# Building the U1/U3 weight sums with accumulating DMAs on the GpSimd queue, with double-buffered sum storage and a new completion semaphore

A Trainium2 kernel in raw Bass, reviewed for correctness before it was run.

## The reference

~~~python
import math
import jax, jax.numpy as jnp
from jax import lax
import numpy as np
D_MODEL = 2048
BATCH = 1
SEQ = 256
DEPTH = 1
CHUNK = 64
HEAD_DIM = 64
T5_HEADS = 16
A_HEADS = T5_HEADS
A_KV_HEADS = 2
A_WINDOW_CHUNKS = 2
A_WIDTH = A_HEADS * HEAD_DIM
B_HEADS = T5_HEADS
B_WIDTH = B_HEADS * HEAD_DIM
B_LATENT = 256
IDX_HEADS = 8
IDX_DIM = 64
TOPK_MAX = 256
B_QBLOCK = 128
C_HEADS = 16
C_WIDTH = C_HEADS * HEAD_DIM
C_PREV_CHUNKS = 8
C_REL_MAX = 256
C_REL_SIZE = CHUNK + C_REL_MAX
T5_PAST_BUCKETS = 24
T5_FUT_BUCKETS = 8
T5_BUCKETS = T5_PAST_BUCKETS + T5_FUT_BUCKETS
T5_PAST_EXACT = 12
T5_FUT_EXACT = 4
T5_MAX_DIST = 128
RMS_EPS = 1e-6
NEG = -1e30
PROJ_SIZES = (
    A_WIDTH, A_KV_HEADS * HEAD_DIM, A_KV_HEADS * HEAD_DIM, A_WIDTH,
    B_WIDTH, B_LATENT, IDX_HEADS * IDX_DIM, IDX_DIM, IDX_HEADS, B_WIDTH,
    C_WIDTH, C_WIDTH, C_WIDTH, C_WIDTH,
    D_MODEL, D_MODEL, D_MODEL,
)
PROJ_COLS = sum(PROJ_SIZES)
kernel_name = "hybrid_chunk_causal_swa_dsa_chunkattn"
def _rmsnorm(x, g):
    xf = x.astype(jnp.float32)
    y = xf * lax.rsqrt(jnp.mean(xf * xf, axis=-1, keepdims=True) + RMS_EPS)
    return (y * g.astype(jnp.float32)).astype(x.dtype)
def _split_cols(p):
    offs = np.cumsum(PROJ_SIZES)[:-1].tolist()
    return jnp.split(p, offs, axis=-1)
def _log_bucket(d, n, exact, max_dist):
    d = jnp.maximum(d, 0)
    df = jnp.maximum(d, 1).astype(jnp.float32)
    large = exact + (jnp.log(df / exact) / math.log(max_dist / exact) * (n - exact)).astype(jnp.int32)
    return jnp.where(d < exact, d, jnp.minimum(large, n - 1))
def _t5_bucket(rel):
    past = _log_bucket(-rel, T5_PAST_BUCKETS, T5_PAST_EXACT, T5_MAX_DIST)
    fut = T5_PAST_BUCKETS + _log_bucket(rel - 1, T5_FUT_BUCKETS, T5_FUT_EXACT, CHUNK)
    return jnp.where(rel > 0, fut, past)
def _band_chunks(t):
    parts = []
    for j in range(A_WINDOW_CHUNKS - 1, 0, -1):
        parts.append(jnp.pad(t[:, :-j], ((0, 0), (j, 0)) + ((0, 0),) * (t.ndim - 2)))
    parts.append(t)
    return jnp.concatenate(parts, axis=2)
def _mixer_a(q, k, v, sink, t5_bias):
    b, s = q.shape[:2]
    nc = s // CHUNK
    grp = A_HEADS // A_KV_HEADS
    w = A_WINDOW_CHUNKS * CHUNK
    q = q.reshape(b, nc, CHUNK, A_KV_HEADS, grp, HEAD_DIM)
    kb = _band_chunks(k.reshape(b, nc, CHUNK, A_KV_HEADS, HEAD_DIM))
    vb = _band_chunks(v.reshape(b, nc, CHUNK, A_KV_HEADS, HEAD_DIM))
    logits = jnp.einsum("bnqgrd,bnkgd->bngrqk", q, kb).astype(jnp.float32) * HEAD_DIM ** -0.5
    qi = jnp.arange(CHUNK, dtype=jnp.int32)
    key_off = jnp.arange(w, dtype=jnp.int32) - (A_WINDOW_CHUNKS - 1) * CHUNK
    rel = key_off[None, :] - qi[:, None]
    bias = t5_bias[:, _t5_bucket(rel)].astype(jnp.float32).reshape(A_KV_HEADS, grp, CHUNK, w)
    valid = (jnp.arange(nc, dtype=jnp.int32)[:, None] * CHUNK + key_off[None, :]) >= 0
    logits = jnp.where(valid[None, :, None, None, None, :], logits + bias, NEG)
    sink_l = sink.astype(jnp.float32).reshape(A_KV_HEADS, grp)[None, None, :, :, None, None]
    m = jnp.maximum(jnp.max(logits, axis=-1, keepdims=True), sink_l)
    p = jnp.exp(logits - m)
    probs = p / (jnp.sum(p, axis=-1, keepdims=True) + jnp.exp(sink_l - m))
    out = jnp.einsum("bngrqk,bnkgd->bnqgrd", probs.astype(vb.dtype), vb)
    return out.reshape(b, s, A_WIDTH)
def _mixer_b(q, ckv, iq, ik, iw, w_uk, w_uv, t5_bias):
    b, s = q.shape[:2]
    nb = s // B_QBLOCK
    k_sel = min(TOPK_MAX, s // 4)
    qs = q.reshape(b, nb, B_QBLOCK, B_HEADS, HEAD_DIM).swapaxes(0, 1)
    iqs = iq.reshape(b, nb, B_QBLOCK, IDX_HEADS, IDX_DIM).swapaxes(0, 1)
    iws = iw.reshape(b, nb, B_QBLOCK, IDX_HEADS).swapaxes(0, 1)
    tpos = jnp.arange(s, dtype=jnp.int32).reshape(nb, B_QBLOCK)
    key_chunk = jnp.arange(s, dtype=jnp.int32) // CHUNK
    def block(args):
        qb, iqb, iwb, tb = args
        rel_h = jax.nn.relu(jnp.einsum("bqhd,bsd->bqhs", iqb, ik).astype(jnp.float32) * IDX_DIM ** -0.5)
        score = jnp.einsum("bqh,bqhs->bqs", iwb.astype(jnp.float32), rel_h) * IDX_HEADS ** -0.5
        adm = key_chunk[None, :] <= (tb // CHUNK)[:, None]
        score = jnp.where(adm[None], score, NEG)
        _, idx = lax.top_k(score, k_sel)
        c_sel = jax.vmap(lambda c, i: c[i])(ckv, idx)
        q_lat = jnp.einsum("bqhd,hdc->bqhc", qb, w_uk)
        logits = jnp.einsum("bqhc,bqkc->bhqk", q_lat, c_sel).astype(jnp.float32) * HEAD_DIM ** -0.5
        rel = idx - tb[None, :, None]
        bias = jnp.moveaxis(jnp.take(t5_bias, _t5_bucket(rel), axis=1), 0, 1).astype(jnp.float32)
        valid = (idx // CHUNK) <= (tb // CHUNK)[None, :, None]
        logits = jnp.where(valid[:, None], logits + bias, NEG)
        p = jax.nn.softmax(logits, axis=-1).astype(c_sel.dtype)
        o_lat = jnp.einsum("bhqk,bqkc->bqhc", p, c_sel)
        return jnp.einsum("bqhc,hcd->bqhd", o_lat, w_uv)
    out = lax.map(block, (qs, iqs, iws, tpos))
    return out.swapaxes(0, 1).reshape(b, s, B_WIDTH)
def _mixer_c(q, k, v, rel_table):
    b, s = q.shape[:2]
    nc = s // CHUNK
    pad = C_PREV_CHUNKS * CHUNK
    band = pad + CHUNK
    q = q.reshape(b, s, C_HEADS, HEAD_DIM)
    k_pad = jnp.pad(k.reshape(b, s, C_HEADS, HEAD_DIM), ((0, 0), (pad, 0), (0, 0), (0, 0)))
    v_pad = jnp.pad(v.reshape(b, s, C_HEADS, HEAD_DIM), ((0, 0), (pad, 0), (0, 0), (0, 0)))
    qi = jnp.arange(CHUNK, dtype=jnp.int32)
    ki = jnp.arange(band, dtype=jnp.int32)
    dist = pad + qi[:, None] - ki[None, :]
    bias = rel_table[:, jnp.clip(dist, -(CHUNK - 1), C_REL_MAX) + CHUNK - 1].astype(jnp.float32)
    def chunk(n):
        qn = lax.dynamic_slice_in_dim(q, n * CHUNK, CHUNK, axis=1)
        kn = lax.dynamic_slice_in_dim(k_pad, n * CHUNK, band, axis=1)
        vn = lax.dynamic_slice_in_dim(v_pad, n * CHUNK, band, axis=1)
        logits = jnp.einsum("bqhd,bkhd->bhqk", qn, kn).astype(jnp.float32) * HEAD_DIM ** -0.5 + bias
        valid = n * CHUNK - pad + ki >= 0
        logits = jnp.where(valid, logits, NEG)
        p = jax.nn.softmax(logits, axis=-1).astype(vn.dtype)
        return jnp.einsum("bhqk,bkhd->bqhd", p, vn)
    out = lax.map(chunk, jnp.arange(nc, dtype=jnp.int32))
    return jnp.moveaxis(out, 0, 1).reshape(b, s, C_WIDTH)
def setup_inputs(seed: int = 0) -> dict:
    key = jax.random.key(seed)
    ks = jax.random.split(key, 14)
    f32 = jnp.float32
    nrm = lambda k, shape, scale: jax.random.normal(k, shape, f32) * scale
    return {
        "x": nrm(ks[0], (BATCH, SEQ, D_MODEL), 1.0),
        "ln_g": 1.0 + nrm(ks[1], (DEPTH, D_MODEL), 0.02),
        "w_in": nrm(ks[2], (DEPTH, D_MODEL, PROJ_COLS), D_MODEL ** -0.5),
        "ckv_g": 1.0 + nrm(ks[3], (DEPTH, B_LATENT), 0.02),
        "w_uk": nrm(ks[4], (DEPTH, B_HEADS, HEAD_DIM, B_LATENT), B_LATENT ** -0.5),
        "w_uv": nrm(ks[5], (DEPTH, B_HEADS, B_LATENT, HEAD_DIM), B_LATENT ** -0.5),
        "sink": nrm(ks[6], (DEPTH, A_HEADS), 0.5),
        "c_rel_bias": nrm(ks[7], (DEPTH, C_HEADS, C_REL_SIZE), 0.2),
        "t5_bias": nrm(ks[8], (T5_HEADS, T5_BUCKETS), 0.2),
        "w_pa": nrm(ks[9], (DEPTH, A_WIDTH, D_MODEL), A_WIDTH ** -0.5),
        "w_pb": nrm(ks[10], (DEPTH, B_WIDTH, D_MODEL), B_WIDTH ** -0.5),
        "w_pc": nrm(ks[11], (DEPTH, C_WIDTH, D_MODEL), C_WIDTH ** -0.5),
        "w_o": nrm(ks[12], (DEPTH, D_MODEL, D_MODEL), D_MODEL ** -0.5),
        "final_g": 1.0 + nrm(ks[13], (D_MODEL,), 0.02),
    }
def reference(x, ln_g, w_in, ckv_g, w_uk, w_uv, sink, c_rel_bias, t5_bias, w_pa, w_pb, w_pc, w_o, final_g):
    for l in range(DEPTH):
        h = _rmsnorm(x, ln_g[l])
        (qa, ka, va, za, qb, ckv, iq, ik, iw, zb, qc, kc, vc, zc, ga, gb, gc) = _split_cols(h @ w_in[l])
        ckv = _rmsnorm(ckv, ckv_g[l])
        ya = _mixer_a(qa, ka, va, sink[l], t5_bias) * jax.nn.silu(za)
        yb = _mixer_b(qb, ckv, iq, ik, iw, w_uk[l], w_uv[l], t5_bias) * jax.nn.silu(zb)
        yc = _mixer_c(qc, kc, vc, c_rel_bias[l]) * jax.nn.silu(zc)
        merged = (jax.nn.sigmoid(ga) * (ya @ w_pa[l])
                  + jax.nn.sigmoid(gb) * (yb @ w_pb[l])
                  + jax.nn.sigmoid(gc) * (yc @ w_pc[l]))
        x = x + merged @ w_o[l]
    return _rmsnorm(x, final_g)
_drawn_inputs = setup_inputs
def setup_inputs(seed=0):
    import zlib
    import numpy as np
    out = dict(_drawn_inputs(seed))
    spreads = {}
    factors = {'ln_g': 5.729,
     'ckv_g': 8.0,
     'sink': 8.0,
     'c_rel_bias': 6.318,
     't5_bias': 4.189,
     'final_g': 2.779}
    for name, (base, spread) in spreads.items():
        noise = np.random.default_rng([zlib.crc32(name.encode()), seed]).standard_normal(out[name].shape)
        drawn = base * np.exp(spread * noise) if base else spread * noise
        out[name] = __import__('jax').numpy.asarray(drawn.astype(out[name].dtype))
    for name, factor in factors.items():
        out[name] = (out[name] * factor).astype(out[name].dtype)
    return out
~~~

## The kernel before

This version passed the check below.

Parts that the change does not touch are left out, as marked.

~~~python
import math
from contextlib import ExitStack
import numpy as np
import concourse.bass as bass
from concourse import mybir
from concourse.alu_op_type import AluOpType as ALU
F32 = mybir.dt.float32
F32R = mybir.dt.float32r
ACT = mybir.ActivationFunctionType
P = 128
SEQ, D = 256, 2048
NT = SEQ // P
KT = D // P
HD = 64
BW = 1024
LAT = 256
IH = 8
CH = 512
EPS, NEG = 1e-6, -1e30
TAKEN = -3e38
SROW = 3 * P
NPAIR = 24
SIZES = dict(qa=1024, ka=128, va=128, za=1024, qb=1024, ckv=256, iq=512, ik=64, iw=8, zb=1024,
             qc=1024, kc=1024, vc=1024, zc=1024, ga=2048, gb=2048, gc=2048)
COL = dict(zip(SIZES, np.cumsum([0] + list(SIZES.values())[:-1]).tolist()))
NS = 3
# ... lines 27 to 36 left out
PRODUCTS = {"11 22": ((2, 0), (4, 1)), "21 12": ((5, 0),), "U1 U3": ((1, 0), (0, 1)), "U2 U4": ((3, 0), (6, 1)),
# ... lines 38 to 40 left out
CHUNKS = ([("kvc", 0, 0), ("v", 0, 0), ("v", 0, 1), ("iq", 0, 0), ("ka", 0, 0)] + quarters("q", 0)
# ... lines 42 to 45 left out
KINDS = [k for k, _, _ in CHUNKS]
PIECES = [{"uk": 1, "uv": 1, "kvc": 8, "iq": 8, "v": 8, "g": 8, "o": 8}.get(k, 4) if k != "G" else len(group_pieces(b, u)) for k, b, u in CHUNKS]
FIRST = np.cumsum([0] + PIECES).tolist()
NPIECE = FIRST[-1]
AT = {key: c for c, key in enumerate(CHUNKS)}
END = {key: FIRST[c + 1] for key, c in AT.items()}
PART = {FIRST[c] + j: (c, j, part, i) for c, k in enumerate(KINDS) if k == "G" for j, (part, i) in enumerate(group_pieces(*CHUNKS[c][1:]))}
USES = {c: [(j, n) for j, (part, _) in enumerate(group_pieces(*CHUNKS[c][1:])) for n, _ in PRODUCTS[part]]
        for c, k in enumerate(KINDS) if k == "G"}
LAST_SUM = {c: max(j for j, n in USES[c] if n == 3) for c in USES}
SUMS = [g for g in range(NPIECE) if g in PART and PART[g][2] == "U1 U3"]
LOADED = [g for g in range(NPIECE) if g not in PART or PART[g][2][0] != "U"]
RAW_OF = {g: d for d, g in enumerate(LOADED)}
N_G = KINDS.count("G")
COPIED = ("kvc", "v", "uv")
SUMMED = ("q", "k", "uk", "ka")
KIND_OF = [k for k, n in zip(KINDS, PIECES) for _ in range(n)]
KW = 456
WIDTHS = dict(kvc=2 * KW, ka=512, uk=512)
BLOCKS = dict(iq=4, ka=1, q=2, k=2, uk=2, z=2)
LEAD = 2
IDX_AT = (3, 6)
IDX_PAIR = {4: 0, 5: 1, 7: 2, 8: 3}
RING = 4
RAWS = 6
WARM = 8
HELD = 6
# ... lines 73 to 77 left out
SLOT_G = dict(slots())
SLOT_AT = {g: i for i, g in SLOT_G.items()}
# ... lines 80 to 85 left out
NARROW_FIRST = narrow_first()
# ... lines 87 to 92 left out
def tanhs_before(c):
    return sum(4 if k == "G" else 2 * (k in "zg") for k in KINDS[:c])
def sums_of(c):
    return KINDS[:c].count("G")
def base(c):
    return 2 * ((c - sums_of(c)) % 2)
def tanhs_z(c):
    return 2 * sum(k == "z" for k in KINDS[:c])
def bucket(rel):
    f = np.float32
    def log_bucket(d, n, exact, most):
        if d < exact:
            return max(d, 0)
        x = np.log(f(d) / f(exact)) / f(math.log(most / exact)) * f(n - exact)
        return min(exact + int(x), n - 1)
    return 24 + log_bucket(rel - 1, 8, 4, 64) if rel > 0 else log_bucket(-rel, 24, 12, 128)
def hybrid_trunk(nc, x, x_t, w_s, bias, ckv_g, sink, final_g, out):
    x_v = x[0].rearrange("(t p) n -> p t n", p=P)
    out_v = out[0].rearrange("(t p) n -> p t n", p=P)
    with ExitStack() as ctx:
        def sb(name, shape, dt=F32):
            return ctx.enter_context(nc.sbuf_tensor(name, shape, dt))
        def sem(name):
            return ctx.enter_context(nc.semaphore(name))
        raw = sb("raw", [P, RAWS, 1024])
        w_hi = sb("w_hi", [P, RING, 1024], F32R)
        w_lo = sb("w_lo", [P, RING, 1024], F32R)
# ... lines 120 to 147 left out
        spare = sb("spare", [P, 1])
        neg_half = sb("neg_half", [P, NT])
        with ExitStack() as attention:
            def early_sb(name, shape):
                return attention.enter_context(nc.sbuf_tensor(name, shape, F32))
            k_b = early_sb("k_b", [P, 8, SEQ])
            v_b = early_sb("v_b", [P, NT, BW])
            silu = early_sb("silu", [P, 2, SEQ])
            kT_a = early_sb("kT_a", [P, 2, SEQ])
            v_a = early_sb("v_a", [P, NT, 2 * HD])
            scores = early_sb("scores", [P, 4, SROW])
            probsT = early_sb("probsT", [P, 4, SROW])
            bias_t = early_sb("bias_t", [P, 2, 2, SROW])
            work = early_sb("work", [P, SROW])
            causal = early_sb("causal", [P, SROW])
            chosen = early_sb("chosen", [P, SROW])
        s_hi = sb("s_hi", [P, NS, 2, 2, P], F32R)
        s_lo = sb("s_lo", [P, NS, 2, 2, P], F32R)
        usum = sb("usum", [P, 2, 1024])
        fin_g = sb("fin_g", [P, D])[:, :]
        h_hi, h_lo = hT[:, :, 0, :], hT[:, :, 1, :]
        y_hi, y_lo = ybuf[:, 0:8, :], ybuf[:, 8:16, :]
        u_hi = ybuf
        u_lo = h_lo
        ln_gT = big[:, 0:KT]
        blocks = big[:, 16:16 + 8 * BW]
        qT = [merged[:, 0:2 * BW].rearrange("p (m s) -> p m s", m=8),
              blocks[:, 0:2 * BW].rearrange("p (m s) -> p m s", m=8),
              blocks[:, 2 * BW:4 * BW].rearrange("p (m s) -> p m s", m=8)]
        kT_c = blocks[:, 4 * BW:6 * BW].rearrange("p (m s) -> p m s", m=8)
        v_c = blocks[:, 6 * BW:8 * BW].rearrange("p (t n) -> p t n", t=NT)
        x_res = blocks[:, 0:4 * BW].rearrange("p (t n) -> p t n", t=NT)
        out_rows = blocks[:, 4 * BW:8 * BW].rearrange("p (t n) -> p t n", t=NT)
        merged_v = merged[:, :].rearrange("p (t n) -> p t n", t=NT)
        ckvT = ybuf[:, 0:4, :].rearrange("p (c s) n -> p c s n", s=2)
        ckvT_hi, ckvT_lo = ckvT[:, :, 0, :], ckvT[:, :, 1, :]
        x_rows = merged[:, :].rearrange("p (t n) -> p t n", t=NT)
# ... lines 185 to 195 left out
        bank = [ctx.enter_context(nc.psum_tensor(f"bank{n}", [P, CH], F32)) for n in range(8)]
# ... lines 197 to 200 left out
        ckvg_in = sem("ckvg_in")
        raw_half = [sem(f"raw_half{j}") for j in range(2)]
        raw_in = [sem(f"raw_in{s}") for s in range(RAWS)]
        bias_in = [sem(f"bias_in{s}") for s in range(2)]
        res_in = sem("res_in")
        fing_in = sem("fing_in")
        stored = sem("stored")
        hi_half = sem("hi_half")
        lo_half = sem("lo_half")
        hi_ready = sem("hi_ready")
        lo_ready = sem("lo_ready")
        used = sem("used")
        act_evac = sem("act_evac")
        dve_evac = sem("dve_evac")
        tanh_ready = sem("tanh_ready")
        carried = sem("carried")
        z_sum = sem("z_sum")
        u_sum = sem("u_sum")
        h_summed = sem("h_summed")
        s_hi_ready = sem("s_hi_ready")
        s_lo_ready = sem("s_lo_ready")
        g_copied = sem("g_copied")
        g_comb = sem("g_comb")
        g_final = sem("g_final")
        p_mul = sem("p_mul")
        zeroed = sem("zeroed")
        ident_ready = sem("ident_ready")
        mask_ready = sem("mask_ready")
        selected = sem("selected")
        nsink_ready = sem("nsink_ready")
        warm_ready = sem("warm_ready")
        table_in = sem("table_in")
        sq_x = sem("sq_x")
        diag_ready = sem("diag_ready")
        row_ready = sem("row_ready")
        row_copied = sem("row_copied")
        uT_hi0 = sem("uT_hi0")
# ... lines 238 to 276 left out
        mT_hi = sem("mT_hi")
        mT_lo = sem("mT_lo")
        sq_ready = sem("sq_ready")
        sum_ready = sem("sum_ready")
        gained = sem("gained")
        normed = sem("normed")
        by_act = sem("by_act")
        row0_done = sem("row0_done")
        part_sum = sem("part_sum")
        part_mean = sem("part_mean")
        def halves(g):
            if g >= NPIECE - 2:
                k = 8 * (g - NPIECE + 2)
                return [ybuf[:, n:n + 4, :].rearrange("p k s -> p (k s)") for n in (k, k + 4)]
            return [w[:, g % RING, 0:width(g)] for w in (w_hi, w_lo)]
        def source(g):
            if g in RAW_OF:
                return raw[:, RAW_OF[g] % RAWS, 0:width(g)]
            return usum[:, int(PART[g][2] == "U2 U4"), :]
        def wait_source(eng, g):
            if g in RAW_OF:
                eng.wait_ge(raw_in[RAW_OF[g] % RAWS], 16 * (RAW_OF[g] // RAWS + 1))
            else:
                n = PART[g][2] == "U2 U4"
                eng.wait_ge(u_sum, 3 * SUMS.index(g - n) + (3 if n else 1))
        def gate_of(c):
            _, b, n = CHUNKS[c]
            if b == 0 and n < 2:
                return gate
            return gx.rearrange("p (t n) s -> p n t s", t=2)[:, n % 2, :, :]
        def wait(eng, s, value):
            if value > 0:
                eng.wait_ge(s, value)
        def width(g):
            if g in PART and PART[g][2] == "21 12":
                return CH
            return WIDTHS.get(KIND_OF[g], 1024)
        def k_rows(p):
            if p < 8:
                return kT_a[:, p // 4, :]
            return (k_b if p < 16 else kT_c)[:, p % 8, :]
        def v_cols(p, kt, h):
            if p < 8:
# ... lines 320 to 325 left out
        def t_of(t):
            return slice(2 * P, 3 * P) if t == 0 else slice(0, 2 * P)
        def s_of(p, t):
            return slice(HD, 2 * P) if p < 8 and t == 1 else t_of(t)
        def two(t):
            return t.rearrange("p (b s) -> p b s", b=2)
        block = ctx.enter_context(nc.Block())
        @block.sync
        def _(sp):
            def load(g):
                if g not in RAW_OF:
                    return
                d = RAW_OF[g]
                n = 1024 if g in PART else width(g)
                if d >= RAWS:
                    last = LOADED[d - RAWS]
                    sp.wait_ge(lo_ready, last + 1)
                    if last in PART and PART[last][2] in ("11 22", "21 12"):
                        sp.wait_ge(u_sum, 3 * sum(k <= last + 2 for k in SUMS))
                sp.dma_start(raw[:, d % RAWS, 0:n], w_s[d, :, 0:n]).then_inc(raw_in[d % RAWS], 16)
            def load_bias(p):
                wait(sp, biased, 4 * (p - 1))
                sp.dma_start(bias_t[:, p % 2, :, :], bias[p].rearrange("p (h n) -> p h n", h=2)
                             ).then_inc(bias_in[p % 2], 16)
            bias_at = {FIRST[AT["q", 0, 2]]: 0, FIRST[AT["q", 0, 3]]: 1}
            for p in range(2, NPAIR):
                bias_at[SLOT_G[2 * (p // 2) - 3] + 6 + p % 2] = p
            for j in range(8):
                if j > 0:
                    sp.dma_start(x_cols(2 * j, 2), x_t[:, 16 + 2 * SEQ * j:16 + 2 * SEQ * (j + 1)]
                                 ).then_inc(xT_in[j], 16)
                if j < 2:
                    sp.dma_start(raw[:, j, 0:KW], w_s[j, :, 0:KW]).then_inc(raw_half[j], 16)
                    sp.dma_start(raw[:, j, KW:2 * KW], w_s[j, :, KW:2 * KW]).then_inc(raw_in[j], 16)
                else:
                    load(j)
            sp.dma_start(ckvg, ckv_g.to_broadcast([P, LAT])).then_inc(ckvg_in, 16)
            sp.dma_start(sinks[:, 0:16], sink.to_broadcast([P, 16])).then_inc(sink_in, 16)
            for g in range(8, NPIECE):
                load(g)
                if g in (8, 9):
                    sp.dma_start(x_rows[:, g - 8, :], x_v[:, g - 8, :]).then_inc(x_in[g - 8], 16)
                if g in bias_at:
                    load_bias(bias_at[g])
                if g == FIRST[AT["P", 2, 1]]:
                    sp.wait_ge(yT_lo, 6)
                    sp.dma_start(x_res, x_v).then_inc(res_in, 16)
                    sp.dma_start(fin_g, final_g.rearrange("(a n) -> a n", a=1).to_broadcast([P, D])
                                 ).then_inc(fing_in, 16)
            for t in range(NT):
                for u, scaled, by_scalar in ((2, 1, 1), (0, 2, 1), (1, 2, 2), (3, 3, 2)):
                    cols = slice(CH * u, CH * (u + 1))
                    sp.wait_ge(normed, 3 * t + scaled)
                    sp.wait_ge(by_act, 2 * t + by_scalar)
                    sp.dma_start(out_v[:, t, cols], x_res[:, t, cols]).then_inc(stored, 16)
            sp.wait_ge(stored, 16 * 8)
        @block.gpsimd
        def _(pool):
            def rms(n, src, width, count):
                pool.wait_ge(ssq_ready, count)
                nc.gpsimd.tensor_scalar(mean_sq[:, n, :], src, 1.0 / width, EPS, ALU.mult, ALU.add
                                        ).then_inc(mean_ready, 1)
                pool.wait_ge(mean_ready, n + 1)
                nc.gpsimd.tensor_tensor(rstd[:, n, :], mean_sq[:, n, :], neg_half[:, 0:NT], ALU.pow
                                        ).then_inc(rstd_ready, 1)
            nc.gpsimd.memset(ones[:, :], 1.0).then_inc(zeroed, 1)
            nc.gpsimd.memset(ident[:, :], 0.0).then_inc(zeroed, 1)
            nc.gpsimd.memset(causal[:, :], 0.0).then_inc(zeroed, 1)
            nc.gpsimd.memset(sinks[:, 16:48], NEG).then_inc(zeroed, 1)
            nc.gpsimd.memset(neg_half[:, :], -0.5).then_inc(zeroed, 1)
            pool.wait_ge(zeroed, 5)
            nc.gpsimd.affine_select(out=ident[:, :], in_=ident[:, :], compare_op=ALU.not_equal, fill=1.0,
                                    base=0, pattern=[[-1, P]], channel_multiplier=1).then_inc(ident_ready, 1)
            nc.gpsimd.memset(causal[0:HD, 3 * HD:4 * HD], NEG).then_inc(mask_ready, 1)
            nc.gpsimd.memset(causal[0:HD, 5 * HD:6 * HD], NEG).then_inc(mask_ready, 1)
            rms(0, ssq[:, :], D, 1)
            rms(1, ssq_c[:, :], LAT, 3)
            for p in range(NPAIR):
                if 8 <= p < 16:
                    pool.wait_ge(selected, 1)
                    pool.wait_ge(bias_in[p % 2], 16 * (p // 2 + 1))
                    b = bias_t[:, p % 2, :, :]
                    nc.gpsimd.tensor_tensor(b, b, chosen[:, :].unsqueeze(1).to_broadcast([P, 2, SROW]), ALU.add
                                            ).then_inc(bm_ready, 1)
            for t in range(NT):
                pool.wait_ge(mean_ready, 3 + t)
                nc.gpsimd.tensor_tensor(rstd[:, 2, t:t + 1], mean_sq[:, 2, t:t + 1], neg_half[:, 0:1], ALU.pow
                                        ).then_inc(rstd_ready, 1)
        @block.scalar
        def _(sc):
            def hi(g):
                if g >= NPIECE:
                    return
                wait_source(sc, g)
                wait(sc, used, END["P", 2, 3] if g >= NPIECE - 2 else g - RING + 1)
                nc.scalar.activation(halves(g)[0], source(g), ACT.Copy).then_inc(hi_ready, 1)
            def attend(g):
                if g - 1 in SLOT_AT:
                    q, odd = divmod(SLOT_AT[g - 1], 2)
                    if not odd:
                        for h in (1, 3):
                            sc.wait_ge(pT_ready, 4 * q + h + 1)
                            wait(sc, pv_ready, q)
# ... lines 429 to 494 left out
            def copy_sums(c):
                sc.wait_ge(used, FIRST[c] + LAST_SUM[c] + 1)
                sc.wait_ge(dve_evac, dves_before(c))
                sc.wait_ge(s_lo_ready, 2)
                nc.scalar.copy(gx[:, 0, :], bank[2][:, :]).then_inc(g_copied, 1)
                nc.scalar.copy(gx[:, 1, :], bank[1][:, :]).then_inc(g_copied, 1)
# ... lines 501 to 512 left out
            for g in range(2):
# ... lines 514 to 516 left out
                sc.wait_ge(raw_half[g], 16)
                nc.scalar.activation(w_hi[:, g, 0:KW], raw[:, g, 0:KW], ACT.Copy).then_inc(hi_half, 1)
                sc.wait_ge(raw_in[g], 16)
                nc.scalar.activation(w_hi[:, g, KW:2 * KW], raw[:, g, KW:2 * KW], ACT.Copy).then_inc(hi_ready, 1)
            for c, (kind, b, u) in enumerate(CHUNKS):
                for j in range(PIECES[c]):
# ... lines 523 to 550 left out
                    if kind == "iq" and j == 3:
                        sc.wait_ge(ckvT_ready, 1)
                        sc.wait_ge(used, END["v", 0, 1])
                        nc.scalar.activation(ckvT_hi, two(bank[7][:, :]), ACT.Copy).then_inc(ckvT_hi_ready, 1)
                        sc.wait_ge(ikT_ready, 1)
                        nc.scalar.copy(ikT, bank[6][:, 0:SEQ]).then_inc(ikT_copied, 1)
# ... lines 557 to 603 left out
        def _(ve):
            def lo(g):
# ... lines 606 to 608 left out
                high, low = halves(g)
                nc.vector.tensor_tensor(low, source(g), high.bitcast(F32), ALU.subtract).then_inc(lo_ready, 1)
            def attend(g):
                if g - 1 in SLOT_AT:
# ... lines 613 to 688 left out
            def sum_chunk(c):
                kind, b, u = CHUNKS[c]
                for n in range(4 if kind == "iq" else 2):
                    dst = {"iq": iqT, "q": qT[b], "k": kT_c, "uk": k_b}[kind][:, 2 * u + n, :]
                    ve.wait_ge(carried, sums_before(c) + n + 1)
                    ins = nc.vector.scalar_tensor_tensor(
                        dst, bank[base(c) + n][:, 0:SEQ], HD ** -0.5 if kind == "q" else 1.0, carried_part(c, n),
                        ALU.mult, ALU.add)
                ins.then_inc(dve_evac, 1)
            def yT_split(b, k):
# ... lines 699 to 723 left out
            def silu_chunk(c):
                _, b, u = CHUNKS[c]
                for half in range(2):
                    ve.wait_ge(carried, sums_before(c) + half + 1)
                    nc.vector.tensor_tensor(gate[:, half, SEQ:CH], bank[base(c) + half][:, 0:SEQ],
                                            gate[:, half, SEQ:CH], ALU.add).then_inc(z_sum, 1)
                for half in range(2):
                    ve.wait_ge(tanh_ready, tanhs_before(c) + half + 1)
                    ins = nc.vector.scalar_tensor_tensor(
                        silu[:, half, :], gate[:, half, 0:SEQ], 1.0, gate[:, half, SEQ:CH], ALU.add, ALU.mult)
                ins.then_inc(dve_evac, 1)
                ve.wait_ge(dve_evac, dves_before(c + 1))
                ve.wait_ge(o_ready, 4 * (4 * b + u + 1))
                for half in range(2):
                    m = 2 * u + half
                    nc.vector.tensor_tensor(qT[b][:, m, :], qT[b][:, m, :], silu[:, half, :], ALU.mult
                                            ).then_inc(y_ready, 1)
            def merge_chunk(c):
                _, b, n = CHUNKS[c]
                ve.wait_ge(used, FIRST[c + 1])
                ve.wait_ge(tanh_ready, tanhs_before(c))
                half = gate_of(c)
                for t in range(NT):
                    dst = merged_v[:, t, CH * n:CH * (n + 1)]
                    acc = bank[base(c) + t][:, :]
                    if b == 0:
                        ins = nc.vector.scalar_tensor_tensor(dst, half[:, t, :], 1.0, acc, ALU.add, ALU.mult)
                    else:
                        nc.vector.scalar_tensor_tensor(half[:, t, :], half[:, t, :], 1.0, acc, ALU.add, ALU.mult
                                                       ).then_inc(p_mul, 1)
                if b > 0:
                    for t in range(NT):
                        ve.wait_ge(p_mul, 8 * (b - 1) + 2 * n + t + 1)
                        dst = merged_v[:, t, CH * n:CH * (n + 1)]
                        ins = nc.vector.tensor_tensor(dst, dst, half[:, t, :], ALU.add)
                ins.then_inc(dve_evac, 1)
            def sum_13(g):
                other = raw[:, RAW_OF[g - 1] % RAWS, CH:2 * CH]
                wait_source(ve, g - 2)
                wait_source(ve, g - 1)
                nc.vector.tensor_tensor(two(source(g)), two(source(g - 2)),
                                        other.unsqueeze(1).to_broadcast([P, 2, CH]), ALU.add).then_inc(u_sum, 1)
            def sum_24(g):
                n = SUMS.index(g)
                u1, u24 = source(g)[:, 0:CH], source(g + 1)
                ve.wait_ge(u_sum, 3 * n + 1)
                nc.vector.tensor_tensor(u24[:, 0:CH], u1, source(g - 2)[:, CH:2 * CH], ALU.add).then_inc(u_sum, 1)
                ve.wait_ge(u_sum, 3 * n + 2)
                nc.vector.tensor_tensor(u24[:, CH:2 * CH], u24[:, 0:CH], source(g - 1), ALU.add).then_inc(u_sum, 1)
            def h_add(k):
                ve.wait_ge(pv_ready, NPAIR // 2)
                n = slice(8 * k, 8 * k + NS)
                nc.vector.tensor_tensor(h_sum[:, :, k, :, :].rearrange("p n t s -> p n (t s)"),
                                        h_hi[:, n, :].bitcast(F32), h_lo[:, n, :].bitcast(F32), ALU.add
                                        ).then_inc(h_summed, 1)
            def h_combine(n):
                a11, a12, a21, a22 = (h_sum[:, :, k, t, :] for t in range(2) for k in range(2))
                ve.wait_ge(h_summed, n + 2)
                if n == 0:
                    ins = nc.vector.tensor_tensor(a22, a21, a22, ALU.subtract)
                elif n == 1:
                    ins = nc.vector.tensor_tensor(a21, a11, a21, ALU.subtract)
                elif n == 2:
                    ins = nc.vector.tensor_tensor(a11, a22, a11, ALU.subtract)
                else:
                    ins = nc.vector.tensor_tensor(a12, a12, a11, ALU.add)
                ins.then_inc(h_summed, 1)
            def sums_lo(k):
                n = slice(k * NS // 2, (k + 1) * NS // 2)
                ve.wait_ge(s_hi_ready, k + 1)
                nc.vector.tensor_tensor(s_lo[:, n, :, :, :], h_sum[:, n, :, :, :], s_hi[:, n, :, :, :].bitcast(F32),
                                        ALU.subtract).then_inc(s_lo_ready, 1)
            def combine(c, n):
                done = 4 * sums_of(c)
                if n == 0:
                    ve.wait_ge(g_copied, 2 * sums_of(c) + 2)
                    nc.vector.tensor_tensor(gx[:, 2, :], gx[:, 0, :], bank[3][:, :], ALU.add).then_inc(g_comb, 1)
                    ve.wait_ge(g_comb, done + 1)
                    nc.vector.tensor_tensor(gx[:, 1, :], gx[:, 1, :], gx[:, 2, :], ALU.subtract).then_inc(g_comb, 1)
                else:
                    ve.wait_ge(g_comb, done + 2)
                    nc.vector.tensor_tensor(gx[:, 3, :], gx[:, 1, :], bank[0][:, :], ALU.subtract).then_inc(g_comb, 1)
                    nc.vector.tensor_tensor(gx[:, 2, :], gx[:, 2, :], bank[0][:, :], ALU.add).then_inc(g_comb, 1)
            def finish_sums(c):
                ve.wait_ge(used, FIRST[c + 1])
                ve.wait_ge(g_comb, 4 * sums_of(c) + 4)
                for a, n in enumerate((5, 4, 6, 7)):
                    nc.vector.tensor_tensor(gx[:, a, :], gx[:, a, :], bank[n][:, :], ALU.add).then_inc(g_final, 1)
            def transpose_lo(n):
                ve.wait_ge(mT_hi, n + 1)
                nc.vector.tensor_tensor(h_lo[:, 2 * n:2 * n + 2, :], two(bank[4 + n % 4][:, :]),
                                        h_hi[:, 2 * n:2 * n + 2, :].bitcast(F32), ALU.subtract).then_inc(mT_lo, 1)
            def residual(u):
# ... lines 817 to 820 left out
                for t in range(NT):
                    nc.vector.tensor_tensor(out_rows[:, t, cols], bank[base(c) + t][:, :],
                                            x_res[:, t, cols], ALU.add).then_inc(sum_ready, 1)
                ve.wait_ge(fing_in, 16)
                for t in range(NT):
# ... lines 826 to 831 left out
            for g in range(2):
                ve.wait_ge(hi_half, g + 1)
                nc.vector.tensor_tensor(w_lo[:, g, 0:KW], raw[:, g, 0:KW], w_hi[:, g, 0:KW].bitcast(F32),
                                        ALU.subtract).then_inc(lo_half, 1)
                if g == 0:
                    uT_first(1)
                ve.wait_ge(hi_ready, g + 1)
                nc.vector.tensor_tensor(w_lo[:, g, KW:2 * KW], raw[:, g, KW:2 * KW],
                                        w_hi[:, g, KW:2 * KW].bitcast(F32), ALU.subtract).then_inc(lo_ready, 1)
                if g == 0:
                    uT_group(1)
            for c, (kind, b, u) in enumerate(CHUNKS):
                for j in range(PIECES[c]):
# ... lines 845 to 859 left out
                    if (kind, u) == ("v", 0) and j == 6:
# ... lines 861 to 863 left out
                        nc.vector.tensor_scalar(ik[:, 1, :].rearrange("p (r d) -> p r d", r=2),
                                                bank[1][:, 0:HD].unsqueeze(1).to_broadcast([P, 2, HD]), r, None,
                                                ALU.mult)
                        nc.vector.tensor_scalar(iw[:, 1, :], bank[1][:, HD:HD + IH], r, None, ALU.mult)
# ... lines 868 to 891 left out
                    if kind == "iq" and j == 3:
                        ve.wait_ge(ckvT_hi_ready, 1)
                        nc.vector.tensor_tensor(ckvT_lo, two(bank[7][:, :]), ckvT_hi.bitcast(F32), ALU.subtract
                                                ).then_inc(ckvT_lo_ready, 1)
                    if kind == "q" and b == 0:
                        n = 4 * u + j
                        if n in IDX_PAIR:
                            for h in (2 * IDX_PAIR[n], 2 * IDX_PAIR[n] + 1):
# ... lines 900 to 903 left out
                                for t in (1, 0):
# ... lines 905 to 908 left out
                                    else:
                                        ins = nc.vector.scalar_tensor_tensor(work[:, cols], scores[:, h % 2, cols], w,
                                                                             work[:, cols], ALU.mult, ALU.add)
                                    ins.then_inc(idx_acc, 1)
                        if n == 9:
# ... lines 914 to 916 left out
                            nc.vector.scalar_tensor_tensor(work[:, :], work[:, :], IH ** -0.5, causal[:, :],
                                                           ALU.mult, ALU.add).then_inc(idx_score, 1)
                    if (kind, b, u) in rounds and j == 3:
                        select_round(rounds[kind, b, u])
                    if (kind, b, u) == ("k", 0, 0) and j == 1:
                        ve.wait_ge(round_done, 16)
                        nc.vector.tensor_scalar(chosen[:, :], work[:, :], TAKEN / 2, NEG, ALU.is_ge, ALU.mult
                                                ).then_inc(selected, 1)
                    if (kind, b, u) == ("g", 0, 0) and j in (4, 5):
                        yT_split(b, j - 4)
                    if (kind, b, u) == ("g", 0, 0) and j in (1, 2):
                        h_add(j - 1)
                    if (kind, b, u) == ("P", 0, 0):
                        h_combine(j)
                    if (kind, b, u) == ("g", 0, 1) and j in (2, 3):
                        sums_lo(j - 2)
                    if kind == "G" and b > 0 and u == 0 and j in (2, 3):
                        yT_split(b, j - 2)
                    if kind == "G" and j in (LAST_SUM[c] + 1, LAST_SUM[c] + 2):
                        combine(c, j - LAST_SUM[c] - 1)
                    if g + 4 in SUMS:
                        sum_13(g + 4)
                    if g + 3 in SUMS:
                        sum_24(g + 3)
                    if (kind, b, u) == ("P", 2, 3) and j >= 1:
                        transpose_lo(2 * j - 2)
                        transpose_lo(2 * j - 1)
                    if kind == "o" and u == 0 and j == 2:
                        transpose_lo(6)
                        transpose_lo(7)
                if kind == "ka":
                    ve.wait_ge(carried, sums_before(c) + 1)
                    for group in range(2):
                        src = slice(HD * group, HD * (group + 1))
                        for dst in (slice(0, HD), slice(HD, P)):
                            ins = nc.vector.tensor_tensor(kT_a[dst, group, :], bank[0][src, 0:SEQ],
                                                          gate[src, 0, SEQ:CH], ALU.add)
                    ins.then_inc(dve_evac, 1)
                if kind in ("v", "uv"):
                    copy_chunk(c)
# ... lines 957 to 966 left out
            ve.wait_ge(sq_ready, 6)
            nc.vector.tensor_reduce(ssq_f[:, :], ssq_o[:, :, 0:3], axis=mybir.AxisListType.X, op=ALU.add
                                    ).then_inc(part_sum, 1)
            ve.wait_ge(part_sum, 1)
            nc.vector.tensor_scalar(mean_f[:, :], ssq_f[:, :], 1.0 / D, EPS, ALU.mult, ALU.add).then_inc(part_mean, 1)
            c = AT["o", 0, 3]
            cols = slice(CH * 3, CH * 4)
            for t in range(NT):
                if t == 0:
                    ve.wait_ge(row0_done, 1)
                else:
                    ve.wait_ge(used, NPIECE)
                nc.vector.tensor_tensor(out_rows[:, t, cols], bank[base(c) + t][:, :], x_res[:, t, cols], ALU.add
                                        ).then_inc(sum_ready, 1)
                ve.wait_ge(sq_ready, 7 + t)
                nc.vector.tensor_scalar(mean_sq[:, 2, t:t + 1], ssq_o[:, t, 3:4], 1.0 / D, mean_f[:, t:t + 1],
                                        ALU.mult, ALU.add).then_inc(mean_ready, 1)
                ve.wait_ge(rstd_ready, 3 + t)
                ve.wait_ge(gained, NT * 3)
# ... lines 986 to 992 left out
        def _(pe):
# ... lines 994 to 996 left out
            def banks_free(c):
# ... lines 998 to 1006 left out
                if KINDS[c] == "G":
                    pe.wait_ge(s_lo_ready, 2)
                    pe.wait_ge(o_ready, 2 * NPAIR)
                if KINDS[c - 1] == "G":
# ... lines 1011 to 1026 left out
            def first_step(g, e, x_part, w_part):
# ... lines 1028 to 1032 left out
                return ins
            def wide_run(g, c, j, n_kt, hl_t, last):
                n_blk = BLOCKS[KINDS[c]]
                wh, _ = parts(g, n_blk * P)
# ... lines 1037 to 1040 left out
                return ins
            def narrow_run(g, c, j, n_kt, hl_t, last):
                n_blk = BLOCKS[KINDS[c]]
                _, wl = parts(g, n_blk * P)
# ... lines 1045 to 1049 left out
            def cols_product(c, j, hl_t):
# ... lines 1051 to 1053 left out
                if g in NARROW_FIRST:
                    pe.wait_ge(lo_ready, g + 1)
                    narrow_run(g, c, j, n_kt, hl_t, False)
                    ins = wide_run(g, c, j, n_kt, hl_t, last)
                else:
                    pe.wait_ge(hi_ready, g + 1)
                    wide_run(g, c, j, n_kt, hl_t, False)
                    pe.wait_ge(lo_ready, g + 1)
                    ins = narrow_run(g, c, j, n_kt, hl_t, last)
                ins.then_inc(used, 1)
            def product(c, j, hi_t, lo_t):
                g = FIRST[c] + j
                pe.wait_ge(lo_ready, g + 1)
                for e in range(2):
                    ins = rows_step(g, c, e, 2 * j + e, 2 * PIECES[c], hi_t, lo_t)
# ... lines 1069 to 1071 left out
            def sum_of(i, k, t):
                return [s[:, i, k, t, :] for s in (s_hi, s_lo)]
            def block_product(n, left, w, half, start, stop):
                wh, wl = (v[:, CH * half:CH * (half + 1)] for v in w)
                mm(bank[n][:, :], left[0], wh, start=start, stop=False)
                mm(bank[n][:, :], left[0], wl, start=False, stop=False)
                return mm(bank[n][:, :], left[1], wh, start=False, stop=stop)
            def group_step(g):
# ... lines 1080 to 1088 left out
                else:
                    left = [block_of(i, k, t) for k in ((0, 1) if part == "p 11 22" else (1, 0)) for t in range(2)]
                pe.wait_ge(lo_ready, g + 1)
                if (j, 1) == min(x for x in USES[c] if x[1] == 1):
                    pe.wait_ge(dve_evac, dves_before(c))
# ... lines 1094 to 1171 left out
            for c, (kind, b, u) in enumerate(CHUNKS):
                banks_free(c)
                for j in range(PIECES[c]):
                    g = FIRST[c] + j
                    if g >= NPIECE - HELD:
                        pe.wait_ge(lo_ready, g + 1)
                        for e in range(2):
                            ins = rows_step(g, c, e, 2 * j + e, KT, h_hi, h_lo, (0,))
                        if g == NPIECE - 1:
                            ins.then_inc(row0_done, 1)
                    elif kind == "kvc":
                        if j > 1:
                            pe.wait_ge(hi_ready, g + 1)
                            pe.wait_ge(uT_lo, 2 * (j + 1))
                            for e in range(2):
                                first_step(g, e, u_hi, 0)
                                first_step(g, e, u_lo, 0)
                            pe.wait_ge(lo_ready, g + 1)
                            for e in range(2):
                                ins = first_step(g, e, u_hi, 1)
# ... lines 1192 to 1265 left out
_INS = ["x", "x_t", "w_s", "bias", "ckv_g", "sink", "final_g"]
# ... lines 1267 to 1311 left out
def kernel(**inputs):
# ... lines 1313 to 1319 left out
    for name in _INS:
        a = _np.ascontiguousarray(laid[name])
        arrays[f"in_{name}_dram"] = a
        args.append(nc.dram_tensor(f"in_{name}_dram", a.shape, _mybir.dt.from_np(a.dtype), kind="ExternalInput").ap())
    args.append(nc.dram_tensor("out_dram", (1, SEQ, D), _mybir.dt.float32, kind="ExternalOutput").ap())
# ... lines 1325 to 1328 left out
~~~

## The change

The change takes the first of the three weight-block additions of each G group off VectorE. GpSimd now copies the "11 22" block from `w_s` into `usum` and adds the second half of the "21 12" block onto both halves with two accumulating DMAs. `usum` gets a second slot so that the next group's sums can be fetched while the current group's are split and multiplied. VectorE keeps only the U2/U4 additions, so `u_sum` drops to two increments per group, and a new semaphore `u_in` reports the DMA-built block.

~~~diff
--- before.py
+++ after.py
@@ -162,9 +162,9 @@
             causal = early_sb("causal", [P, SROW])
             chosen = early_sb("chosen", [P, SROW])
         s_hi = sb("s_hi", [P, NS, 2, 2, P], F32R)
         s_lo = sb("s_lo", [P, NS, 2, 2, P], F32R)
-        usum = sb("usum", [P, 2, 1024])
+        usum = sb("usum", [P, 2, 2, 1024])
         fin_g = sb("fin_g", [P, D])[:, :]
         h_hi, h_lo = hT[:, :, 0, :], hT[:, :, 1, :]
         y_hi, y_lo = ybuf[:, 0:8, :], ybuf[:, 8:16, :]
         u_hi = ybuf
@@ -215,8 +215,9 @@
         tanh_ready = sem("tanh_ready")
         carried = sem("carried")
         z_sum = sem("z_sum")
         u_sum = sem("u_sum")
+        u_in = sem("u_in")
         h_summed = sem("h_summed")
         s_hi_ready = sem("s_hi_ready")
         s_lo_ready = sem("s_lo_ready")
         g_copied = sem("g_copied")
@@ -291,15 +292,18 @@
             return [w[:, g % RING, 0:width(g)] for w in (w_hi, w_lo)]
         def source(g):
             if g in RAW_OF:
                 return raw[:, RAW_OF[g] % RAWS, 0:width(g)]
-            return usum[:, int(PART[g][2] == "U2 U4"), :]
+            n = PART[g][2] == "U2 U4"
+            return usum[:, SUMS.index(g - n) % 2, int(n), :]
         def wait_source(eng, g):
             if g in RAW_OF:
                 eng.wait_ge(raw_in[RAW_OF[g] % RAWS], 16 * (RAW_OF[g] // RAWS + 1))
             else:
-                n = PART[g][2] == "U2 U4"
-                eng.wait_ge(u_sum, 3 * SUMS.index(g - n) + (3 if n else 1))
+                if PART[g][2] == "U1 U3":
+                    eng.wait_ge(u_in, 48 * SUMS.index(g) + 48)
+                else:
+                    eng.wait_ge(u_sum, 2 * SUMS.index(g - 1) + 2)
         def gate_of(c):
             _, b, n = CHUNKS[c]
             if b == 0 and n < 2:
                 return gate
@@ -340,9 +344,9 @@
                 if d >= RAWS:
                     last = LOADED[d - RAWS]
                     sp.wait_ge(lo_ready, last + 1)
                     if last in PART and PART[last][2] in ("11 22", "21 12"):
-                        sp.wait_ge(u_sum, 3 * sum(k <= last + 2 for k in SUMS))
+                        sp.wait_ge(u_sum, 2 * sum(k <= last + 2 for k in SUMS))
                 sp.dma_start(raw[:, d % RAWS, 0:n], w_s[d, :, 0:n]).then_inc(raw_in[d % RAWS], 16)
             def load_bias(p):
                 wait(sp, biased, 4 * (p - 1))
                 sp.dma_start(bias_t[:, p % 2, :, :], bias[p].rearrange("p (h n) -> p h n", h=2)
@@ -406,8 +410,19 @@
                     pool.wait_ge(bias_in[p % 2], 16 * (p // 2 + 1))
                     b = bias_t[:, p % 2, :, :]
                     nc.gpsimd.tensor_tensor(b, b, chosen[:, :].unsqueeze(1).to_broadcast([P, 2, SROW]), ALU.add
                                             ).then_inc(bm_ready, 1)
+            pool.wait_ge(s_lo_ready, 2)
+            for n, g in enumerate(SUMS):
+                if n > 1:
+                    pool.wait_ge(lo_ready, SUMS[n - 2] + 2)
+                    pool.wait_ge(u_sum, 2 * (n - 1))
+                pool.dma_start(source(g), w_s[RAW_OF[g - 2], :, :]).then_inc(u_in, 16)
+                pool.wait_ge(u_in, 48 * n + 16)
+                for half in range(2):
+                    ins = pool.dma_start(source(g)[:, CH * half:CH * (half + 1)], w_s[RAW_OF[g - 1], :, CH:2 * CH],
+                                         accum_op=ALU.add)
+                    ins.then_inc(u_in, 16)
             for t in range(NT):
                 pool.wait_ge(mean_ready, 3 + t)
                 nc.gpsimd.tensor_tensor(rstd[:, 2, t:t + 1], mean_sq[:, 2, t:t + 1], neg_half[:, 0:1], ALU.pow
                                         ).then_inc(rstd_ready, 1)
@@ -756,20 +771,16 @@
                         ve.wait_ge(p_mul, 8 * (b - 1) + 2 * n + t + 1)
                         dst = merged_v[:, t, CH * n:CH * (n + 1)]
                         ins = nc.vector.tensor_tensor(dst, dst, half[:, t, :], ALU.add)
                 ins.then_inc(dve_evac, 1)
-            def sum_13(g):
-                other = raw[:, RAW_OF[g - 1] % RAWS, CH:2 * CH]
-                wait_source(ve, g - 2)
-                wait_source(ve, g - 1)
-                nc.vector.tensor_tensor(two(source(g)), two(source(g - 2)),
-                                        other.unsqueeze(1).to_broadcast([P, 2, CH]), ALU.add).then_inc(u_sum, 1)
             def sum_24(g):
                 n = SUMS.index(g)
                 u1, u24 = source(g)[:, 0:CH], source(g + 1)
-                ve.wait_ge(u_sum, 3 * n + 1)
+                wait_source(ve, g - 2)
+                wait_source(ve, g - 1)
+                wait_source(ve, g)
                 nc.vector.tensor_tensor(u24[:, 0:CH], u1, source(g - 2)[:, CH:2 * CH], ALU.add).then_inc(u_sum, 1)
-                ve.wait_ge(u_sum, 3 * n + 2)
+                ve.wait_ge(u_sum, 2 * n + 1)
                 nc.vector.tensor_tensor(u24[:, CH:2 * CH], u24[:, 0:CH], source(g - 1), ALU.add).then_inc(u_sum, 1)
             def h_add(k):
                 ve.wait_ge(pv_ready, NPAIR // 2)
                 n = slice(8 * k, 8 * k + NS)
@@ -933,10 +944,8 @@
                     if kind == "G" and b > 0 and u == 0 and j in (2, 3):
                         yT_split(b, j - 2)
                     if kind == "G" and j in (LAST_SUM[c] + 1, LAST_SUM[c] + 2):
                         combine(c, j - LAST_SUM[c] - 1)
-                    if g + 4 in SUMS:
-                        sum_13(g + 4)
                     if g + 3 in SUMS:
                         sum_24(g + 3)
                     if (kind, b, u) == ("P", 2, 3) and j >= 1:
                         transpose_lo(2 * j - 2)
~~~

## The check

The check is the build for the chip, then a run in the instruction-level simulator with its race detector on. The run must end, and the outputs must be finite and agree with the reference within bounds. The ways it can end:

A. it passes
B. a data race: two accesses to the same memory (SBUF, PSUM or DRAM) that nothing orders, a PSUM bank conflict among them
C. a semaphore race: a wait that different increments can meet, or an increment or clear that is not ordered with a wait and can change what the wait sees
D. deadlock or hang: instructions wait on each other for ever, whether the build finds the cycle, the simulator stops, or the run times out
E. NaN or inf turns up in an output or on the way
F. wrong values: finite, but they differ from the reference by more than the check allows
G. a read of memory that was never written or still holds another tile's data, or an access out of bounds
H. the build refuses the kernel: no space, an operand or instruction that the hardware rules do not allow, or a check of the builder such as low-precision accumulation
I. the chip stops the program with an error

## The review, before the run

**`u_in`, the place that deserves the least trust.** Each group puts three DMAs on one semaphore: the copy, then two accumulates, 16 each and 48 in total. There are two kinds of wait.

- GpSimd's own wait, `pool.wait_ge(u_in, 48 * n + 16)`, comes when exactly 48n + 16 has been issued. It can only be met when everything has landed, so every accumulate follows its copy.
- The readers' wait is `eng.wait_ge(u_in, 48 * SUMS.index(g) + 48)`, made by ScalarE in `hi` and by VectorE in `sum_24`. It is exact only if nothing beyond 48n + 48 can be issued before that group's three DMAs have landed.

Tracing GpSimd for the second kind:

- n = 0: issue the copy (total 16), wait for 16, issue accumulates A0 and A1 (total 48). There is no wait after them.
- n = 1: `if n > 1` is false, so the copy into slot 1 is issued at once (total 64).

Four DMAs now share the semaphore, and the first group's readers wait for 48. The values 16 (copy 0) + 16 (A0) + 16 (copy 1) add up to 48 without A1. Partial completions over the 16 SDMA engines can reach 48 with A1 still in flight.

Being on one queue does not help. The Trainium skill's DMA page says that completion is not FIFO per issuing engine, and that two in-flight DMAs sharing a semaphore can satisfy an earlier wait; it asks for one semaphore per in-flight slot.

For n ≥ 2 the guards `lo_ready >= SUMS[n - 2] + 2` and `u_sum >= 2 * (n - 1)` prove only that group n−2 is consumed. Group n−1's accumulates may still be open when copy n is issued, so the hole recurs every trip. The old code's `raw_in[s]` and `bias_in[s]` use one semaphore per slot and gate each reload on consumption. `u_in` does not follow that pattern, although `usum` now has two slots.

**`usum` slot reuse: safe.** Copy n overwrites the slot of group n−2. `lo_ready >= SUMS[n-2] + 2` covers the low splits of both U pieces, and those come after the ScalarE high splits they subtract. The `u_sum` wait covers `sum_24`.

**`u_sum` counts: consistent.** There are two increments per group. The inner wait is 2n + 1, the U2/U4 wait is 2n + 2, and the raw-slot release is `2 * sum(...)`.

**Memory shared with attention.** By the shown shapes the attention tensors take 43.5 KiB. The late ones grow from 28 to 36 KiB, so space suffices.
- If the late tensors reuse that space in order, `usum` now also lies over `v_a`, `scores` and the start of `probsT`.
- The first DMA waits for `s_lo_ready` 2. VectorE reaches that after `h_add` waited for `pv_ready` 12, so the last PV products are ordered first.
- The shifted `fin_g` still waits for `yT_lo` 6.

**Accumulates.** A0 and A1 write disjoint 512-column halves and only share a DRAM source. All operands are F32. Accumulate is allowed from GpSimd, which is the issuer.

**Values.** `w_s[RAW_OF[g-2]]` and columns `CH:2*CH` of `w_s[RAW_OF[g-1]]` are the same data `sum_13` read from `raw`, added once in fp32. Apart from the ordering, the numbers match.

**Deadlock: none found.** `sums_lo(1)` runs at `("g", 0, 1)`, j = 3, and the first `sum_24` should come later in VectorE order. GpSimd reads DRAM, so it does not depend on `raw` slots. Its final `rstd` work follows all groups.

**Raw slots.** `sum_24` now waits for both raw sources itself, and reloads wait for the matching `u_sum`.

Remaining doubts are the hidden chunk order and the builder's handling of the accumulating DMA.

Chances: A 0.12, B 0.09, C 0.68, D 0.04, E 0.01, F 0.02, G 0.01, H 0.03, I 0.00.

Forecast: C

## The result

The version failed with a semaphore race.

~~~text
SemaphoreRace: Activation (I-2183) waits for semaphore $138 u_in >= 48, which can be met by Pool (I-865) (incremented it to 16), Pool (I-867) (incremented it to 32), Pool (I-868) (incremented it to 48) and also by Pool (I-865) (incremented it to 16), Pool (I-867) (incremented it to 32), Pool (I-868) (incremented it to 48), Pool (I-869) (incremented it to 64), Pool (I-872) (incremented it to 96): on hardware the wait may pass after either.
~~~

## The repair

A later version passed the same check. Against the failing version:

~~~diff
--- before.py
+++ after.py
@@ -416,18 +416,19 @@
                 if n > 1:
                     pool.wait_ge(lo_ready, SUMS[n - 2] + 2)
                     pool.wait_ge(u_sum, 2 * (n - 1))
                 pool.dma_start(source(g), w_s[RAW_OF[g - 2], :, :]).then_inc(u_in, 16)
                 pool.wait_ge(u_in, 48 * n + 16)
                 for half in range(2):
                     ins = pool.dma_start(source(g)[:, CH * half:CH * (half + 1)], w_s[RAW_OF[g - 1], :, CH:2 * CH],
                                          accum_op=ALU.add)
                     ins.then_inc(u_in, 16)
+                pool.wait_ge(u_in, 48 * n + 48)
             for t in range(NT):
                 pool.wait_ge(mean_ready, 3 + t)
                 nc.gpsimd.tensor_tensor(rstd[:, 2, t:t + 1], mean_sq[:, 2, t:t + 1], neg_half[:, 0:1], ALU.pow
                                         ).then_inc(rstd_ready, 1)
         @block.scalar
         def _(sc):
             def hi(g):
                 if g >= NPIECE:
                     return
~~~

## Why

**Cause.** One semaphore, `u_in`, counts three DMAs per group: the copy and two accumulates, 16 each. The readers, through `wait_source`, wait with

`eng.wait_ge(u_in, 48 * SUMS.index(g) + 48)`

That total shows that group's DMAs have landed only if no further DMA on `u_in` can be issued before they have. In the failing version nothing on GpSimd made the next copy wait for the current group's accumulates.

**Counting the trips in GpSimd order.**

- n = 0: the copy brings the total to 16. `pool.wait_ge(u_in, 48 * n + 16)` waits for 16. The two accumulates bring the issued total to 32 and 48. The trip ends without a wait.
- n = 1: the guard `if n > 1` is false, so the copy into the other `usum` slot is issued at once, for a total of 64.

Four DMAs have now been issued, and the first group's reader asks for 48. The first copy landed before either accumulate was issued. The accumulates and the second copy, however, have no wait between them. First copy, one accumulate and second copy make 16 + 16 + 16 = 48 without the other accumulate. Partial counts over the 16 SDMA engines can add up to 48 while an accumulate is still running.

**The message.** The waiter is on Activation with threshold 48, which fits the wait in `hi` for the first group (48 * 0 + 48). I-865, I-867 and I-868, incrementing to 16, 32 and 48, are the copy and two accumulates of trip 0. I-869, to 64, is the copy of trip 1. I-872, to 96, is its second accumulate. The checker says that the wait "can be met by" the first three and also by a set holding the later ones.

I-872 does not look able to help on hardware. It is issued only after GpSimd has waited for 64, when exactly 64 has been issued, so the first four DMAs have landed and the count is past 48 without it. The evidence does not settle why the checker lists it and omits the increment to 80. The copy I-869 is enough to make the wait ambiguous.

**Later trips.** For n ≥ 2 the guards on `lo_ready` and `u_sum` prove that group n − 2 has been consumed. They say nothing of the accumulates of group n − 1, so by the code the gap returns. The report shows only the first instance.

**The repair.** One line at the end of each trip:

`pool.wait_ge(u_in, 48 * n + 48)`

At that point exactly 48n + 48 has been issued, so the wait passes only when all three DMAs of the trip have landed. Only then can copy n + 1 be issued. A reader's threshold can therefore be met by one set of increments only, both in `hi` and in `sum_24`. This cures the disorder instead of hiding it, because the overlap between one group's accumulates and the next group's copy is gone. The price is that overlap. The second `usum` slot still lets the next group be fetched while the current one is split and multiplied.

The repair contains nothing else. The two-slot `usum`, the new `u_sum` counts, the slot-reuse guards and the accumulating DMAs stayed as they were, and that version passed. A semaphore per `usum` slot would be another shape of cure; not run.

## On a chip

Yes, it could do harm: ScalarE or VectorE could read a U1/U3 block before one half had received its addition, and wrong weights could go into the products without an error. This rests on the code and on the Trainium skill's DMA page, which says that two in-flight DMAs sharing a semaphore can satisfy an earlier wait and reports stale data from it on trn2. No chip run of this kernel is shown.

## The review in hindsight

The review forecast C and named the cause. The deciding step was to separate two waits on `u_in`. GpSimd's `48 * n + 16` comes when exactly that much has been issued, so it is exact. The readers' `48 * SUMS.index(g) + 48` is exact only if nothing more can be issued before that group's three DMAs have landed. Counting trip n = 1, where "`if n > 1` is false, so the copy into slot 1 is issued at once (total 64)", showed the 16 + 16 + 16 combination, and the message lists that same 64 as a possible contributor.

It went on to check that the guards for n ≥ 2 cover group n − 2 and leave group n − 1 open, instead of taking the presence of guards as enough. The parts it closed as safe were left unchanged by the repair, and that version passed.

## What to carry to other kernels

When several DMAs count on one semaphore, compare each wait's threshold with the total that can have been issued before the transfers it stands for have landed; if that total is larger, the wait does not show which transfers landed. Do this separately for the issuer's own wait and for the readers on other engines. When a change adds a second buffer, look at the first trips that skip the reuse guard: guards that protect the buffer being overwritten need not order the semaphore. Two shapes of cure to check are a wait for the full count before the next issue, which was run here, and a semaphore for each in-flight slot, where the slot's next issue must also be ordered after its readers' waits.
